# A change to a kernel

A Trainium2 kernel in raw Bass. Each change is traced through the code before it is run; then its result is given, and at the end why.

## The inputs

From the reference program:

~~~python
D_MODEL = 2048
BATCH = 1
SEQ = 256
DEPTH = 1
N_MIXERS = 3
D_FF = 4 * D_MODEL
D_PLE = 256
NORM_EPS = 1e-6
LN_EPS = 1e-5
NEG = -1e30
NSA_HEADS = 16
NSA_KV_HEADS = 4
NSA_HPG = NSA_HEADS // NSA_KV_HEADS
NSA_HEAD_DIM = D_MODEL // NSA_HEADS
NSA_CMP_LEN = 32
NSA_CMP_STRIDE = 16
NSA_CMP_HIDDEN = NSA_HEAD_DIM
NSA_SEL_LEN = 64
NSA_SEL_TOPK = 16
NSA_SEL_LOCAL = 2
NSA_WINDOW = 512
NSA_Q_BLOCK = 32
NSA_FORCE = 1e9
NSA_IN_WIDTH = NSA_HEADS * NSA_HEAD_DIM + 6 * NSA_KV_HEADS * NSA_HEAD_DIM + 3 * NSA_HEADS
CONV_WIDTH = 31
CONV_INNER = D_MODEL
GLA_HEADS = 4
GLA_DK = D_MODEL // 2 // GLA_HEADS
GLA_DV = D_MODEL // GLA_HEADS
GLA_GATE_RANK = 16
GLA_GATE_NORM = 16.0
GLA_CHUNK = 64
GLA_IN_WIDTH = 2 * GLA_HEADS * GLA_DK + 2 * GLA_HEADS * GLA_DV + GLA_GATE_RANK
MIX_WIDTH = D_MODEL
BLOCK = 128
EPS = 1e-6
SWA_HEADS = 16
SWA_KV_HEADS = 2
SWA_HEAD_DIM = 64
SWA_GROUP = SWA_HEADS // SWA_KV_HEADS
WINDOW = 128
REL_BUCKETS = 32
REL_MAX_DIST = 128
MLA_HEADS = 8
def setup_inputs(seed=0):
    out = dict(first_inputs(seed))
    for name, value in second_inputs(seed + 1).items():
        if name != "x":
            out[name + "_2"] = value
    return out
def setup_inputs(seed=0):
    import zlib
    import numpy as np
    out = dict(_drawn_inputs(seed))
    spreads = {}
    factors = {'norm_mix': 8.0,
     'norm_ffn': 3.435,
     'norm_ple': 200.0,
     'norm_final': 2.675,
     'nsa_cmp_pos_k': 8.0,
     'nsa_cmp_pos_v': 8.0,
     'b_mod_2': 3.643,
     'attn_norm_g_2': 8.0,
     'swa_sinks_2': 26.67,
     'rel_bias_2': 3.228,
     'mla_q_norm_g_2': 8.0,
     'mla_kv_norm_g_2': 8.0,
     'mlp_norm_g_2': 6.149,
     'final_norm_g_2': 21.9}
    for name, (base, spread) in spreads.items():
        noise = np.random.default_rng([zlib.crc32(name.encode()), seed]).standard_normal(out[name].shape)
        drawn = base * np.exp(spread * noise) if base else spread * noise
        out[name] = __import__('jax').numpy.asarray(drawn.astype(out[name].dtype))
    for name, factor in factors.items():
        out[name] = (out[name] * factor).astype(out[name].dtype)
    return out
~~~

## The kernel

This version passes the check below. Parts that the changes do not touch are left out, as marked.

~~~python
from contextlib import ExitStack, contextmanager
import concourse.bass as bass
from concourse import mybir
import numpy as np
F32 = mybir.dt.float32
F32R = mybir.dt.float32r
BF16 = mybir.dt.bfloat16
ALU = mybir.AluOpType
ACT = mybir.ActivationFunctionType
AX = mybir.AxisListType
P = 128
S = 256
D = 2048
T = S // P
KC = D // P
BANKS = KC // 2
NW = 512
NG = D // NW
# ... lines 19 to 24 left out
CMP_LEN, CMP_STRIDE = 32, 16
N_CMP = (S - CMP_LEN) // CMP_STRIDE + 1
CPAD = 32
SWA_HEADS, SWA_KV, SWA_D, WINDOW, BUCKETS = 16, 2, 64, 128, 32
MLA_HEADS, Q_RANK, KV_RANK, NOPE, ROPE, VD = 8, 384, 128, 128, 64, 128
QK = NOPE + ROPE
GT = 3 * P
# ... lines 32 to 35 left out
PARTS = 4
ROWS = P // PARTS
class Counts:
    def __init__(self):
        self.n, self.reg, self.per = {}, None, {}
    def at(self, sem, ahead=0):
        v = self.n.get(sem, 0) + ahead
        return self.reg * self.per[sem] + v if self.reg is not None and self.per.get(sem) else v
    def next(self, sem, k=1):
        self.n[sem] = self.n.get(sem, 0) + k
        return self.at(sem)
@contextmanager
def loop(engine, counts, trips, per):
    before = dict(counts.n)
# ... lines 50 to 53 left out
    moved = {s: v - before.get(s, 0) for s, v in counts.n.items() if v != before.get(s, 0)}
    assert moved == per, moved
    for s, k in per.items():
        counts.n[s] = before.get(s, 0) + k * trips
def program(nc, a):
    with ExitStack() as ctx:
        base = (nc.sbuf_base + 63) // 64 * 64
        cursor = [base]
        def place(name, shape, dt=F32, at=None):
            size = int(np.prod(shape[1:])) * (2 if dt == BF16 else 4)
            where = cursor[0] if at is None else at
            if at is None:
# ... lines 66 to 89 left out
        U = area(43008)
# ... lines 91 to 106 left out
        xn = place("xn", [P, T, D], at=U)
# ... lines 108 to 130 left out
        ident = place("ident", [P, P])
        flip = place("flip", [P, P])
# ... lines 133 to 145 left out
        affine = place("affine", [P, KC])
# ... lines 147 to 155 left out
        tmp = place("tmp", [P, 2, S], at=work)
        ps = ctx.enter_context(nc.psum_tensor("ps", [P, 8, 512], F32))
        modrow = place("modrow", [6 * KC, P], at=work + 4096)
        rows_scratch = nc.dram_tensor("modulation_rows", [6 * KC, P], F32).ap()
        scratch = nc.dram_tensor("bias_by_distance", [SWA_HEADS, 2, GT], F32R).ap()
        def sem(name):
            return ctx.enter_context(nc.semaphore(name))
# ... lines 163 to 170 left out
        x_first, w_first, c_landed, mix_landed, mix_turned, mix_col = sem("x_first"), sem("w_first"), sem("c_landed"), sem("mix_landed"), sem("mix_turned"), sem("mix_col")
        c_turned_in, c_col, in_squares, wide_ready, wide_turned, row_ready = sem("c_turned_in"), sem("c_col"), sem("in_squares"), sem("wide_ready"), sem("wide_turned"), sem("row_ready")
        c_spread, rows_landed, aux_landed, consts = sem("c_spread"), sem("rows_landed"), sem("aux_landed"), sem("consts")
        rows_turned, cols_ready, c_sigmoid, c_ready = sem("rows_turned"), sem("cols_ready"), sem("c_sigmoid"), sem("c_ready")
        bias_placed, bias_sum, bias_table, bias_stored = sem("bias_placed"), sem("bias_sum"), sem("bias_table"), sem("bias_stored")
        h_ready, squares, squares_v, mean_ready = sem("h_ready"), sem("squares"), sem("squares_v"), sem("mean_ready")
# ... lines 177 to 182 stand in the diff
        scaled_a, scaled_v, turned, x_upper, x_ready = sem("scaled_a"), sem("scaled_v"), sem("turned"), sem("x_upper"), sem("x_ready")
        mod_cols = sem("mod_cols")
        gain_landed, p_landed, p_turned, p_upper, p_ready = sem("gain_landed"), sem("p_landed"), sem("p_turned"), sem("p_upper"), sem("p_ready")
        pv_done = sem("pv_done")
        ple_gate = sem("ple_gate")
        mod_turned, mod_rows, mod_rows_stored, gain_row = sem("mod_turned"), sem("mod_rows"), sem("mod_rows_stored"), sem("gain_row")
# ... lines 189 to 222 left out
        HALVES = [(0, 2 * NW), (2 * NW, 2 * NW)]
        def slot_view(t, slot, k, n):
            return t[:, slot, 0:k * n].rearrange("p (k n) -> p k n", n=n)
        def std_steps(n):
            return [(0, 2, 0, n), (2, 2, 0, n)]
        def gate_view(t, g, branch):
# ... lines 229 to 234 stand in the diff
            return (1 + j // 2, j % 2) if kind == "nsa" else (1 + j % 2, j // 2)
        def late_scores(sb, kind):
            both = ps[:, sb + 1:sb + 3, :]
            if kind == "nsa":
                return both.rearrange("p b (h k) -> p (b h) k", k=S)
            return both.rearrange("p b (c k) -> p c b k", k=S)
        block = ctx.enter_context(nc.Block())
        @block.sync
        def _(sp):
# ... lines 244 to 250 left out
            def unit(src, K, N, frees=(lower_ready, 2)):
# ... lines 252 to 256 left out
                sp.dma_start(dst, src).then_inc(landed[slot], 16)
            def mod_unit(row, col):
# ... lines 259 to 262 left out
                src = w_mod[row, col].rearrange("(m b) (q n) -> b q m n", b=ROWS, q=PARTS)
                for m in range(PARTS):
                    sp.dma_start(modraw[:, slot, m * NW:(m + 1) * NW], src[:, :, m, :]).then_inc(mod_landed[slot], 16)
# ... lines 266 to 356 left out
            for t in range(T):
                for i, ready, count in ((2, out_v, 1), (0, out_a, 1), (1, out_a, 2), (3, out_v, 2)):
                    sp.wait_ge(ready, 2 * t + count)
# ... lines 360 to 363 left out
        def _(pool):
            c = Counts()
            def link(op):
                op.then_inc(pool_step, 1)
                pool.wait_ge(pool_step, c.next(pool_step))
            nc.gpsimd.memset(ident[:], 0.0)
            nc.gpsimd.memset(flip[:], 0.0)
# ... lines 371 to 375 left out
            nc.gpsimd.affine_select(out=flip[:], in_=flip[:], compare_op=ALU.not_equal, fill=1.0,
                                    base=-(P - 1), pattern=[[1, P]], channel_multiplier=1)
            link(nc.gpsimd.affine_select(out=ident[:], in_=ident[:], compare_op=ALU.not_equal, fill=1.0,
# ... lines 379 to 385 left out
            nc.gpsimd.tensor_copy(ident_b[:], ident[:]).then_inc(consts, 1)
# ... lines 387 to 393 left out
            nc.gpsimd.tensor_copy(flip_r[:], flip[:]).then_inc(bias_placed, 1)
# ... lines 395 to 415 left out
            for i in range(4):
                for part in range(2):
                    src = bass.AP(scratch.tensor, (8 * i + part) * GT, [[1, P], [2 * GT, 4], [1, 2 * P]])
                    pool.dma_start(toes[:, part, i], src).then_inc(toe_landed[i], 16)
            pool.wait_ge(pv_done, len(NSA_JOBS) + 4)
            for m, gain in ((2, gain1), (5, gain2)):
                src = bass.AP(rows_scratch.tensor, m * D, [[0, P], [1, D]])
                pool.dma_start(gain[:], src).then_inc(gain_row, 16)
# ... lines 424 to 426 left out
        def _(act):
            c = Counts()
            st = dict(unit=0, step=0)
            def link(op):
                op.then_inc(act_step, 1)
                act.wait_ge(act_step, c.next(act_step))
            def split(K, N, spec, first):
# ... lines 434 to 437 left out
                elif first or st["step"] == 1:
# ... lines 439 to 444 left out
                src = slot_view(raw, slot, K, N)[:, k0:k0 + nk, n0:n0 + nn]
                dst = slot_view(upper, st["step"] % SLOTS, nk, nn)
                nc.scalar.activation(dst, src, ACT.Copy).then_inc(upper_ready, 1)
# ... lines 448 to 521 left out
            def rescale(norms):
                for t in range(T):
                    if t:
                        act.wait_ge(scaled_v, 4 * norms)
                    nc.scalar.activation(h[:, t, :], h[:, t, :], ACT.Copy,
                                         scale=norm[:, 2, 2 + t:3 + t]).then_inc(h_rescaled, 1)
            def to_features(gain, shift=None, ahead=SLOTS, behind_scales=None, behind=None):
                if not behind:
                    act.wait_ge(rstd_ready, c.at(rstd_ready))
                b0 = 4 * ((st_groups() + 1) % 2)
                def scale(q):
                    nc.scalar.activation(xn[:, 0, q * NW:(q + 1) * NW], h[:, 0, q * NW:(q + 1) * NW], ACT.Copy,
                                         scale=norm[:, 2, 0:1]).then_inc(scaled_a, 1)
                if not behind:
                    scale(0)
                    scale(1)
                if behind_scales:
                    behind_scales()
                for b in range(BANKS):
                    if b in (1, 3) and not behind:
                        scale((b + 3) // 2)
# ... lines 543 to 550 stand in the diff
                            op = nc.scalar.activation(xs[:, k, 0, :], src, ACT.Identity, scale=gain[:, k:k + 1],
                                                      bias=shift[:, k:k + 1])
                    op.then_inc(x_upper, 1)
                    if b >= ahead:
                        split(4, NW, std_steps(NW)[b % 2], b % 2 == 0)
                    if behind and b in behind:
                        behind[b]()
            def st_groups():
                return c.n.get("groups", 0)
# ... lines 560 to 568 left out
            def tile_squares(t, half_):
                def f():
                    if t == 0:
                        if half_ == 0:
                            act.wait_ge(x_first, 16)
                        for i in range(2):
                            act.wait_ge(x_landed[2 * half_ + i], 16)
                    o = half_ * 2 * NW
                    nc.scalar.activation(summed[:].rearrange("p a s -> p (a s)"), h[:, t, o:o + 2 * NW], ACT.Square,
                                         accum_out=sumsq[:, t, half_:half_ + 1]).then_inc(in_squares, 1)
# ... lines 579 to 641 left out
            def job_exps(n, kind, scale):
                for t in range(T):
                    act.wait_ge(bias_ready, c.next(bias_ready))
                    for j in range(HPG):
# ... lines 646 to 651 left out
                        b, half_ = late_place(kind, j)
                        src = ps[:, sb, P * j:P * j + P] if t == 0 else ps[:, sb + b, S * half_:S * half_ + S]
                        o = P * HPG * t + w * j
                        col = HPG * t + j
                        op = nc.scalar.activation(prob[:, n % 2, o:o + w], src, ACT.Exp,
# ... lines 657 to 673 left out
            def attention(jobs, base, scale_of, after_first=None, ahead_of_last=0):
                for n in range(len(jobs) + 2):
# ... lines 676 to 686 left out
                    if n >= 2:
                        part = mix_parts(jobs, n - 2, base)
                        if part:
                            k, m, src = part
                            act.wait_ge(pv_done, base + n - 1)
                            nc.scalar.activation(xs[:, k:k + m, 0, :], src, ACT.Copy).then_inc(mix_upper, 1)
            SCALE = {"nsa": DH ** -0.5, "swa": 1.0, "mla": QK ** -0.5}
            attention(NSA_JOBS, 0, SCALE.get, compressed_turned)
# ... lines 695 to 703 left out
            def upper_pair(b, bank):
                act.wait_ge(turned, c.next(turned))
                for k in (2 * b, 2 * b + 1):
                    op = nc.scalar.activation(xs[:, k, 0, :], ps[:, bank, S * (k % 2):S * (k % 2) + S], ACT.Copy,
                                              scale=vcol[:, COL["ffn"] + k:COL["ffn"] + k + 1])
                op.then_inc(x_upper, 1)
            def tile_squares(t, half_):
                o = half_ * 2 * NW
                nc.scalar.activation(summed[:].rearrange("p a s -> p (a s)"), h[:, t, o:o + 2 * NW], ACT.Square,
                                     accum_out=sumsq[:, t, half_:half_ + 1]).then_inc(row_squares, 1)
                act.wait_ge(row_squares, c.next(row_squares))
            def raw_features():
                for s in range(8):
                    split(4, NW, std_steps(NW)[s % 2], s % 2 == 0)
                    if s == 2:
                        none(0)
                        bank = 4 * (st_groups() % 2) + 2
                    if s >= 4:
                        upper_pair(s - 4, bank + s % 2)
                for s in range(8):
                    split(4, NW, std_steps(NW)[s % 2], s % 2 == 0)
                    if s in (0, 1, 6, 7):
                        b = s + 4 if s < 2 else s
                        upper_pair(b, bank + b % 2)
# ... lines 728 to 785 left out
            def last_squares():
                junk = summed[:].rearrange("p a s -> p (a s)")
                def square_of(src, sums, t, sem_):
# ... lines 789 to 822 left out
            def heads_out(turn, dst, b, n):
                act.wait_ge(heads_turned, turn)
# ... lines 825 to 864 left out
            attention(LATE_JOBS, len(NSA_JOBS), SCALE.get,
# ... lines 866 to 870 left out
            to_features(affine[:], modcol[:, 3, :])
# ... lines 872 to 887 left out
        def _(dve):
            c = Counts()
            st = dict(unit=0, step=0, mod=0)
            def link(op):
                op.then_inc(dve_step, 1)
                dve.wait_ge(dve_step, c.next(dve_step))
            def split(K, N, spec, first):
# ... lines 895 to 898 left out
                src = slot_view(raw, slot, K, N)[:, k0:k0 + nk, n0:n0 + nn]
                up, low = (slot_view(x, st["step"] % SLOTS, nk, nn) for x in (upper, lower))
                nc.vector.tensor_tensor(low, src, up, ALU.subtract).then_inc(lower_ready, 1)
                st["step"] += 1
                c.next("steps")
            def add_mod(k):
                slot = st["mod"] % 2
                dve.wait_ge(mod_landed[slot], c.next(mod_landed[slot], 16 * PARTS))
                for m in range(PARTS):
# ... lines 908 to 912 left out
                    else:
                        op = nc.vector.scalar_tensor_tensor(modacc[:], w, s, modacc[:], ALU.mult, ALU.add)
# ... lines 915 to 917 left out
            def store_mod(m):
# ... lines 919 to 923 left out
                link(nc.vector.tensor_reduce(modsum[:].rearrange("p (i q) -> p i q", q=PARTS),
                                             ps[:, 2, :].rearrange("p (i b q) -> p i q b", b=ROWS, q=PARTS), AX.X, ALU.add))
                by_part = lambda v: v.rearrange("p (q i) -> p i q", q=PARTS)
                op = nc.vector.tensor_tensor(by_part(dst), modsum[:].rearrange("p (i q) -> p i q", q=PARTS), by_part(b), ALU.add)
# ... lines 928 to 931 left out
            def group(before=(), n=NW, mods=None, store=None, at=(3, 6), start=0):
                for s in range(start, 8):
# ... lines 934 to 936 left out
                    if s == 3 and store is not None:
                        store_mod(store)
                    if mods is not None and s in at:
# ... lines 940 to 945 left out
            def own_before():
                if c.n.get("groups", 0):
                    dve.wait_ge(evacuated, c.at("groups"))
            def columns_out(parity, dst):
                def f(ahead):
                    dve.wait_ge(half_copied, c.next(half_copied))
                    done(nc.vector.tensor_tensor(dst, ps[:, 4 * parity:4 * parity + 4, 0:S], half[:], ALU.add))
                return f
            def square(parity):
                def f(ahead):
                    dve.wait_ge(half_copied, c.next(half_copied))
                    done(nc.vector.tensor_tensor(summed[:], ps[:, 4 * parity:4 * parity + 4, 0:S], half[:], ALU.add))
# ... lines 958 to 969 left out
            def add_rows(parity, g, gain=None, row_scale=None):
                def f(ahead):
# ... lines 972 to 974 left out
                    if row_scale is not None:
                        for t in range(T):
                            op = nc.vector.scalar_tensor_tensor(hv[:, t], ps[:, 4 * parity + t, :], row_scale[:, t:t + 1], hv[:, t],
                                                                ALU.mult, ALU.add)
                        done(op)
                        return
                    if gain is None:
                        done(nc.vector.tensor_tensor(hv, rows_of(parity), hv, ALU.add))
# ... lines 983 to 986 left out
                    done(nc.vector.tensor_tensor(hv, sv, hv, ALU.add))
# ... lines 988 to 993 left out
            def square_piece(i, junk, sem_):
                o, n = PIECES[i]
                v = h[:, 1, o:o + n]
                nc.vector.tensor_tensor_reduce(junk[:, 0:n], v, v, 1.0, 0.0, ALU.mult, ALU.add,
# ... lines 998 to 1004 left out
            def mean(pieces):
                dve.wait_ge(squares, c.next(squares))
                nc.vector.tensor_reduce(norm[:, 0, 0:2], sumsq[:, :, 0:pieces], AX.X, ALU.add).then_inc(mean_ready, 1)
# ... lines 1008 to 1014 left out
            def scale_tile(shift=None, gain=None):
                for q in range(4):
                    nc.vector.tensor_scalar(xn[:, 1, q * NW:(q + 1) * NW], h[:, 1, q * NW:(q + 1) * NW],
                                            norm[:, 2, 1:2], None, ALU.mult).then_inc(scaled_v, 1)
                if shift is not None:
                    nc.vector.scalar_tensor_tensor(affine[:], shift[1], 1.0, gain, ALU.add, ALU.mult).then_inc(mod_cols, 1)
# ... lines 1021 to 1038 stand in the diff
                    if shift is not None:
                        dve.wait_ge(x_ready, c.at(x_ready, b + 1))
                    if b >= ahead:
                        split(4, NW, std_steps(NW)[b % 2], b % 2 == 0)
                    if behind and b in behind:
                        behind[b]()
                    if mods is not None and b in mods:
                        add_mod(mods[b])
                c.next(x_ready, BANKS)
            def mean_of(t):
                nc.vector.tensor_reduce(norm[:, 0, t:t + 1], sumsq[:, t, 0:len(PIECES)], AX.X, ALU.add).then_inc(mean_ready, 1)
# ... lines 1050 to 1052 left out
            def final_norm(gain, bank):
# ... lines 1054 to 1059 left out
                for t in range(T):
# ... lines 1061 to 1065 left out
                    link(nc.vector.tensor_tensor(sv, ps[:, bank + t, :], gain[:, o:o + n], ALU.mult))
                    nc.vector.tensor_tensor(hv, sv, hv, ALU.add).then_inc(tile_added, 1)
# ... lines 1068 to 1088 left out
            def input_factor(ahead):
                dve.wait_ge(in_squares, 2 * T)
                nc.vector.tensor_reduce(norm[:, 0, 0:2], sumsq[:, :, 0:2], AX.X, ALU.add).then_inc(mean_ready, 1)
# ... lines 1092 to 1094 left out
                for t in range(T):
                    op = nc.vector.tensor_scalar(rstd_wide[:, t, :], ident[:], 0.0, norm[:, 2, t:t + 1], ALU.mult, ALU.add)
# ... lines 1097 to 1109 left out
            def bias_table_out():
                dve.wait_ge(bias_flipped, 1)
                dve.wait_ge(bias_placed, 1)
                src = ps[0:SWA_HEADS, 4, P:2 * P]
                nc.vector.tensor_copy(table[:, 1, P:2 * P], src).then_inc(bias_upper, 1)
                dve.wait_ge(bias_upper, 1)
                nc.vector.tensor_tensor(table[:, 0, P:2 * P], src, table[:, 1, P:2 * P], ALU.subtract).then_inc(bias_table, 1)
# ... lines 1117 to 1150 left out
            def blocks(i, half_):
                def f(ahead):
                    src = heads[:, 16 + 4 * i:20 + 4 * i, :].rearrange("p g (m b) -> p g m b", b=CMP_STRIDE)
                    dst = blk[:, CMP_STRIDE * half_:CMP_STRIDE * (half_ + 1), 0:NSA_G * N_CMP].rearrange("p l (g n) -> p g n l", n=N_CMP)
                    o = COL["kv"[i]] + CMP_STRIDE * half_
                    for g in range(NSA_G):
                        op = nc.vector.tensor_tensor(dst[:, g], src[:, g, half_:half_ + N_CMP],
                                                     vcol[:, o:o + CMP_STRIDE].unsqueeze(1).to_broadcast([P, N_CMP, CMP_STRIDE]),
                                                     ALU.add)
                    if half_:
# ... lines 1161 to 1178 left out
            def gates_sum(ahead):
                dve.wait_ge(gate_half, 1)
                done(nc.vector.tensor_tensor(gsum[:, 1, :], ps[0:48, 4, 0:S], gsum[:, 0, :], ALU.add))
# ... lines 1182 to 1187 left out
            for t in range(T):
                for j in range(HPG):
                    src = ps[:, 6 + t, P * j:P * j + P].rearrange("p (g n) -> p g n", n=CPAD)[:, :, 0:N_CMP]
                    dst = cprob[:, t].rearrange("p (g j) n -> p g j n", g=NSA_G)[:, :, j, 0:N_CMP]
                    op = nc.vector.scalar_tensor_tensor(
                        dst, src, DH ** -0.5, cmask[:, 0, t].unsqueeze(1).to_broadcast([P, NSA_G, N_CMP]), ALU.mult, ALU.add)
# ... lines 1194 to 1199 left out
            def compressed_probs():
                dve.wait_ge(c_exp, 1)
                link(nc.vector.tensor_reduce(cstat[:, 1, :], flat, AX.X, ALU.add))
# ... lines 1203 to 1221 left out
            def mix_lower(jobs, n):
# ... lines 1223 to 1226 left out
                if kind == "swa":
                    k, w, src = 2 * i, 2, ps[:, 6 + i % 2, :].rearrange("p (c s) -> p c s", s=S)
                else:
                    k, w = (4 * i if kind == "nsa" else 8 + 4 * i), 4
                    src = ps[:, 6:8, :].rearrange("p b (c s) -> p (b c) s", s=S)
# ... lines 1232 to 1234 left out
            def maxima(job, m, t):
# ... lines 1236 to 1238 left out
                src = ps[:, sb, :].rearrange("p (h k) -> p h k", k=P) if t == 0 else late_scores(sb, kind)
# ... lines 1240 to 1243 left out
                if kind == "swa":
# ... lines 1245 to 1247 left out
                    nc.vector.tensor_tensor(stat[:, 4, par, HPG * t:HPG * t + HPG], sinks[:, heads_], minus,
                                            ALU.add).then_inc(sink_ready, 1)
# ... lines 1250 to 1309 left out
            def lower_pair(b, bank):
                dve.wait_ge(x_upper, c.next(x_upper))
# ... lines 1312 to 1315 left out
                op.then_inc(x_ready, 1)
                c.next(x_ready)
            def raw_features(p0, mods):
                bank = 4 * ((p0 + NG - 1) % 2) + 2
# ... lines 1320 to 1423 left out
            def mean_of_both():
# ... lines 1425 to 1427 left out
                nc.vector.scalar_tensor_tensor(norm[:, 0, 0:2], norm[:, 0, 2:4], EPS, norm[:, 0, 0:2], ALU.mult,
                                               ALU.add).then_inc(mean_ready, 1)
# ... lines 1430 to 1471 left out
            def latent_squares(t):
                def f(ahead):
# ... lines 1474 to 1476 left out
                    for i, (o, n) in enumerate(LATENTS):
                        op = nc.vector.tensor_tensor_reduce(half_flat[:, 0:n], tok[:, t, o:o + n], tok[:, t, o:o + n], 1.0, 0.0,
                                                            ALU.mult, ALU.add, norm[:, 0, 2 * i + t:2 * i + t + 1])
# ... lines 1480 to 1504 left out
            def rotate_second(x1, x2, o2, cos, sin, t1, t2):
                nc.vector.tensor_tensor(t1, x2, cos, ALU.mult)
                link(nc.vector.tensor_tensor(t2, x1, sin, ALU.mult))
                return nc.vector.tensor_tensor(o2, t1, t2, ALU.add)
# ... lines 1509 to 1518 left out
            def rotate_queries(t, half_):
# ... lines 1520 to 1522 left out
                if half_ == 0:
# ... lines 1524 to 1550 left out
            nc.vector.tensor_tensor(kn[:, 4, :], ps[:, 0, 0:S], half[:, 0, :], ALU.add).then_inc(kn_first, 1)
            dve.wait_ge(half_copied, c.next(half_copied))
            done(nc.vector.tensor_tensor(kn[:, 5:8, :], ps[:, 1:4, 0:S], half[:, 1:4, :], ALU.add))
# ... lines 1554 to 1557 left out
            shift = (modcol[:, 3, :], modcol[:, 4, :])
            project(gain1, first_step=SLOTS + 2, shift=shift, gain_cols=vcol[:, COL["mlp"]:COL["mlp"] + KC])
            to_features(None, shift)
# ... lines 1561 to 1564 left out
        def _(pe):
            c = Counts()
            st = dict(step=0)
            mm = nc.tensor.matmul
            def parity():
                return c.n.get("groups", 0) % 2
            def bank_free(p):
                if c.reg is not None or c.n.get("groups", 0) >= 2:
# ... lines 1573 to 1581 left out
            def rows(x, par, k, kk, up, low, first, last, tiles=range(T)):
                n = up.shape[-1]
                for t in tiles:
                    out = ps[:, 4 * par + t, 0:n]
                    xu, xl = (x[:, k, j, t * P:(t + 1) * P] for j in range(2))
                    mm(out, xu, up[:, kk, :], start=first, stop=False)
                    mm(out, xu, low[:, kk, :], start=False, stop=False)
                    op = mm(out, xl, up[:, kk, :], start=False, stop=last)
                return op
            def columns(x, par, s, up, low):
                for kk in range(2):
                    k = 2 * s + kk
                    both = x[:, k].rearrange("p j s -> p (j s)")
                    for f in range(4):
                        mm(ps[:, 4 * par + f, :], up[:, kk, f * P:(f + 1) * P], both, start=(k == 0), stop=False,
                           skip_group_check=True)
                for kk in range(2):
                    k = 2 * s + kk
                    for f in range(4):
                        op = mm(ps[:, 4 * par + f, 0:S], low[:, kk, f * P:(f + 1) * P], x[:, k, 0, :],
# ... lines 1602 to 1638 left out
            def group_raw(form, x):
                p = st["par"] = (st["par"] + 1) % 2
                b0 = 4 * (1 - p)
                c.next("groups")
                def turn(b):
                    if b == 0:
                        pe.wait_ge(x_first, 16)
                    else:
                        pe.wait_ge(x_landed[b // 2], 16)
                    for k in (2 * b, 2 * b + 1):
                        for t in range(T):
                            o = S * (k % 2) + t * P
                            op = nc.tensor.transpose(ps[:, b0 + b % 4, o:o + P], h[:, t, k * P:(k + 1) * P], ident[:])
                    op.then_inc(turned, 1)
                turn(0)
                keep_running(4)
                turn(1)
                turn_c()
                keep_running(1)
                for s in range(8):
                    pe.wait_ge(x_ready, s + 1)
                    up, low = step(2, NW)
                    form(x, p, s, up, low).then_inc(step_used, 1)
                    if s == 0:
                        pe.wait_ge(c_col, 1)
                    for b in (2, 3) if s == 0 else (s + 3,) if s < 5 else ():
                        turn(b)
# ... lines 1666 to 1686 stand in the diff
                    c.next("groups")
                for s in range(8):
# ... lines 1689 to 1694 stand in the diff
                pe.wait_ge(mod_added, wait)
                pe.wait_ge(evacuated, c.at("groups", before))
# ... lines 1697 to 1705 stand in the diff
            nc.tensor.transpose(ps[:, 1, 0:KC], vrow[0:KC, 0, :], ident[0:KC, 0:KC]).then_inc(mix_turned, 1)
            def turn_c():
                pe.wait_ge(c_spread, 1)
                nc.tensor.transpose(ps[:, 6, 0:PARTS * KC], vrow[0:PARTS * KC, 4, :],
                                    ident[0:PARTS * KC, 0:PARTS * KC]).then_inc(c_turned_in, 1)
            def turn_vectors():
                pe.wait_ge(wide_ready, 1)
                pe.wait_ge(evacuated, 1)
                for t in range(T):
                    op = nc.tensor.transpose(ps[:, 1, t * P:(t + 1) * P], rstd_wide[:, t, :], ident[:])
                op.then_inc(wide_turned, 1)
                pe.wait_ge(rows_landed, 16 * 9)
                for j, n in ((0, 84), (1, P), (2, CMP_LEN)):
                    op = nc.tensor.transpose(ps[:, 0, j * P:j * P + n], vrow[0:n, j, :], ident[0:n, 0:n])
# ... lines 1720 to 1727 left out
            def sums_and_bias():
                sum_mod(PARTS * KC)
                pe.wait_ge(aux_landed, 16 * 5)
                mm(ps[:, 4, 0:SWA_HEADS], onehot[:], relb[:], start=True, stop=True).then_inc(bias_sum, 1)
            def flip_bias():
                pe.wait_ge(bias_column, 1)
                mm(ps[0:SWA_HEADS, 4, P:2 * P], brow[:], flip[:], start=True, stop=True).then_inc(bias_flipped, 1)
# ... lines 1735 to 1739 left out
            def hidden_layer(i):
                pe.wait_ge(blk_ready, i + 1)
                for l in range(CMP_LEN):
                    r = slice(64 * (l % 2), 64 * (l % 2) + 64)
                    op = mm(ps[r, 2, 0:P], blk[:, l, :], raw_weights(UNITS[i][l // 16], l % 16),
# ... lines 1745 to 1747 left out
            def fold_hidden(i):
                def f():
                    pe.wait_ge(hidden_copied, i + 1)
                    out = ps[:, 2, P:P + NSA_G * N_CMP]
                    mm(out, hsum[:], ident[:, 0:NSA_G * N_CMP], start=True, stop=False)
                    mm(out, hsum[:], ident[:, 64:64 + NSA_G * N_CMP], start=False, stop=True).then_inc(hidden_folded, 1)
                return f
            def compressed_keys():
# ... lines 1756 to 1758 left out
                mm(ps[:, 3, 0:P], w, hid[:, :, 3 * CPAD:4 * CPAD], start=True, stop=True).then_inc(direct_used, 1)
            def compressed_scores():
                pe.wait_ge(cmp_stored, 1)
                for u in range(2):
                    for g in range(NSA_G):
                        op = mm(ps[CPAD * g:CPAD * g + CPAD, 6 + u, :], kcmp[:, g, :],
# ... lines 1765 to 1767 left out
            def turn_scores():
                pe.wait_ge(c_copied, 1)
                for t in range(T):
                    for j in range(HPG):
                        o = S * (j % 2) + t * P
                        op = nc.tensor.transpose(ps[:, 6 + t, P * j:P * j + P], crows[:, j // 2, o:o + P], ident[:])
                op.then_inc(c_scores, 1)
            def turn_gates():
                pe.wait_ge(gate_sum, 1)
                for t in range(T):
                    op = nc.tensor.transpose(ps[:, 5, P * t:P * t + 48], gsum[:, 0, t * P:(t + 1) * P], ident[0:48, 0:48])
# ... lines 1779 to 1784 left out
            for k in range(KC):
                mm(ps[0:48, 4, :], up[:, k, :], xs[:, k].rearrange("p j s -> p (j s)"), start=(k == 0), stop=False,
                   skip_group_check=True)
                op = mm(ps[0:48, 4, 0:S], low[:, k, :], xs[:, k, 0, :], start=False, stop=(k == KC - 1),
# ... lines 1789 to 1794 left out
            def compressed_values():
# ... lines 1796 to 1798 left out
                for g in range(NSA_G):
                    if g == 2:
                        pe.wait_ge(evacuated, c.at("groups"))
                    for j in range(HPG):
                        op = mm(ps[:, (6, 7, 0, 1)[g], j * DH:(j + 1) * DH], hid[:, g, (3 - j) * CPAD:(7 - j) * CPAD], w,
# ... lines 1804 to 1806 left out
            def score(n, kind, i, b):
# ... lines 1808 to 1810 left out
                for t in range(T):
# ... lines 1812 to 1817 left out
                    for j in range(HPG):
                        bank, half_ = late_place(kind, j)
                        outs.append(ps[:, sb, P * j:P * j + P] if t == 0 else ps[:, sb + bank, S * half_:S * half_ + S])
                    for j in range(HPG):
# ... lines 1822 to 1825 left out
                        if kind == "nsa":
                            op = mm(out, heads[:, hh, t * P:(t + 1) * P], heads[:, 24 + 4 * b + i, 0:w], start=first, stop=False,
                                    skip_group_check=True)
                        elif kind == "swa":
                            op = mm(out, qa[r, hh // 2, t * P:(t + 1) * P], ka[r, i // 2, hh % 2, 0:w], start=first, stop=False,
                                    skip_group_check=True)
                        else:
                            op = mm(out, qn[:, hh, t * P:(t + 1) * P], kn[:, hh, 0:w], start=first, stop=False,
                                    skip_group_check=True)
                    for j in range(HPG):
                        hh = HPG * i + j
                        r = slice(0, P) if t == 0 else slice(64 * (hh % 2), 64 * (hh % 2) + 64)
                        if kind == "mla":
                            op = mm(outs[j], qr[r, hh // 2, t * P:(t + 1) * P], kr[r, hh % 2, 0:w], start=False, stop=False,
                                    skip_group_check=True)
                    if kind == "swa":
                        for part in (1, 0):
                            if t == 0:
                                op = mm(ps[:, sb, :], flip_r[:], toes[:, part, i, :, P:S], start=False, stop=(part == 0),
# ... lines 1845 to 1847 left out
                            for b_ in range(2):
                                op = mm(ps[:, sb + 1 + b_, :], flip_r[:], pairs[:, b_], start=False, stop=(part == 0),
                                        skip_group_check=True)
                    if kind != "swa":
                        mask = causal_b[:].unsqueeze(1)
                        if t == 0:
                            op = mm(ps[:, sb, :], ident_b[:], mask.to_broadcast([P, 4, P]), start=False, stop=True, skip_group_check=True)
                        else:
                            for b_ in (1, 2):
                                out = ps[:, sb + b_, :].rearrange("p (h k) -> p h k", k=S)[:, :, P:S]
                                op = mm(out, ident_b[:], mask.to_broadcast([P, 2, P]), start=False, stop=True, skip_group_check=True)
                    op.then_inc(scores, 1)
            def turn_probs(n, kind):
# ... lines 1861 to 1866 left out
                for j in range(HPG):
                    bank, o = tb + j // 2, S * (j % 2)
                    p = prob[:, n % 2, :]
                    nc.tensor.transpose(ps[:, bank, o:o + P], p[:, P * j:P * j + P], ident[:])
                    nc.tensor.transpose(ps[:, bank, o + P:o + S], p[:, 512 + S * j:512 + S * j + P], ident[:])
                    op = nc.tensor.transpose(ps[:, tb + 2, P * j:P * j + P], p[:, 512 + S * j + P:512 + S * j + S], ident[:])
                op.then_inc(prob_turned, 1)
            def mix(n, kind, i, b):
# ... lines 1875 to 1877 left out
                if kind != "nsa" or not b:
                    if c.n.get(mix_ready, 0):
                        pe.wait_ge(mix_ready, c.at(mix_ready, -1 if kind == "swa" and i else 0))
                    c.next(mix_ready)
                for j in range(HPG):
# ... lines 1883 to 1892 left out
                    if kind == "nsa" and not b:
                        mm(out, vcmp[:, hh, :], cprobT[:, i, :], start=first, stop=False, skip_group_check=True)
                        first = False
                    mm(out, v[0], probT[:, n % 2, S * j:S * j + S], start=first, stop=False, skip_group_check=True)
                    op = mm(out[:, P:S], v[1], probT[:, n % 2, 1024 + P * j:1024 + P * j + P], start=False, stop=True,
# ... lines 1898 to 1945 left out
            def turn_raw(b):
                def f():
                    pe.wait_ge(evacuated, last_out if b >= 6 else last_out - 1 if b >= 4 else last_out - 2)
                    if b >= 2:
                        pe.wait_ge(x_ready, BANKS + b - 1)
# ... lines 1951 to 1954 left out
                    op.then_inc(turned, 1)
                return f
            def features_ready(s):
                pe.wait_ge(x_ready, BANKS + s + 1)
# ... lines 1959 to 2011 left out
            def turn_modulation():
                pe.wait_ge(mod_stored, 6)
                nc.tensor.transpose(ps[0:6 * KC, 2, 0:P], modcol[:].rearrange("p m k -> p (m k)"),
                                    ident[:]).then_inc(mod_turned, 1)
# ... lines 2016 to 2113 left out
def shape_constants():
    half_ = ROPE // 2
# ... lines 2116 to 2139 left out
~~~

## The check

Each version is built for the chip and then run in the instruction-level simulator with its race detector on. The run must end, and the outputs must be finite and agree with the reference within bounds. A version can fail by a data race, a semaphore race, a deadlock, NaN or inf, wrong values, a read of memory that it has not written, or a refusal by the build. The simulator fills memory that was never written with NaN and refuses most reads of bytes that still belong to an earlier tile. The race detector takes semaphore waits and drains, with what follows from them, as order. Queue order serves between TensorE's matmuls and transposes, except in the row-tile case below; on another engine it does not order a compute instruction's write after an earlier compute instruction's read, whatever the distance. It also counts as data races, when nothing orders them, two engines on one PSUM bank and 32-partition quadrant, reads included; two matmuls from different row tiles of one tiling mode into one bank and quadrant; and two Pool instructions in which different Q7 cores both read or both write the same 16 partitions, the cores being counted from each operand's start partition. A wait on an engine's compute instruction covers its earlier compute instructions. Most reads of SBUF or PSUM bytes last written under another tensor's name are refused, padding included.

## Change 1, to the kernel above

~~~diff
--- before.py
+++ after.py
@@ -177,6 +177,7 @@
         rms_ready, rstd_ready = sem("rms_ready"), sem("rstd_ready")
         h_squared, gained, h_rescaled = sem("h_squared"), sem("gained"), sem("h_rescaled")
         row_squares, row_scales = sem("row_squares"), sem("row_scales")
+        first_upper, first_shifted = sem("first_upper"), sem("first_shifted")
         tile_summed, embed_out = sem("tile_summed"), sem("embed_out")
         tile_done, tile_added, early_squares, pregained = sem("tile_done"), sem("tile_added"), sem("early_squares"), sem("pregained")
         out_a, out_v = sem("out_a"), sem("out_v")
@@ -229,6 +230,8 @@
             return gates[:, t, :].rearrange("p (h b) -> p h b", b=3)[:, HPG * g:HPG * g + HPG, branch]
         NSA_JOBS = [("nsa", g, b) for g in range(NSA_G) for b in range(2)]
         LATE_JOBS = [("swa", i, 0) for i in range(4)] + [("mla", i, 0) for i in range(2)]
+        def crossed_place(k):
+            return (k, 0) if k < 2 else ((k // 2 + 1) % 4, k % 2)
         def banks_of(kind):
             return (3, 0) if kind == "nsa" else (0, 3)
         def late_place(kind, j):
@@ -543,8 +546,14 @@
                     if b == 0 and shift is not None:
                         act.wait_ge(mod_cols, c.next(mod_cols))
                     act.wait_ge(turned, c.next(turned))
+                    if b == 1 and shift is not None:
+                        act.wait_ge(first_shifted, c.next(first_shifted))
                     for k in (2 * b, 2 * b + 1):
-                        src = ps[:, b0 + b % 4, S * (k % 2):S * (k % 2) + S]
+                        bank, half_ = (b % 4, k % 2) if shift is None else crossed_place(k)
+                        src = ps[:, b0 + bank, S * half_:S * half_ + S]
+                        if k == 1 and shift is not None:
+                            op.then_inc(first_upper, 1)
+                            act.wait_ge(first_shifted, c.next(first_shifted))
                         if shift is None:
                             op = nc.scalar.activation(xs[:, k, 0, :], src, ACT.Copy, scale=gain[:, k:k + 1])
                         else:
@@ -1021,18 +1030,30 @@
                     dve.wait_ge(mod_cols, c.next(mod_cols))
             def to_features(gain, shift=None, ahead=SLOTS - 1, mods=None, behind=None):
                 b0 = 4 * ((c.n.get("groups", 0) + 1) % 2)
+                def shifted(k):
+                    bank, half_ = crossed_place(k)
+                    return nc.vector.tensor_scalar(tmp[:, k % 2, :], ps[:, b0 + bank, S * half_:S * half_ + S], affine[:, k:k + 1],
+                                                   shift[0][:, k:k + 1], ALU.mult, ALU.add)
                 for b in range(BANKS):
-                    dve.wait_ge(x_upper, c.next(x_upper))
-                    for k in (2 * b, 2 * b + 1):
-                        src = ps[:, b0 + b % 4, S * (k % 2):S * (k % 2) + S]
-                        if shift is None:
+                    if shift is None:
+                        dve.wait_ge(x_upper, c.next(x_upper))
+                        for k in (2 * b, 2 * b + 1):
+                            src = ps[:, b0 + b % 4, S * (k % 2):S * (k % 2) + S]
                             op = nc.vector.scalar_tensor_tensor(xs[:, k, 1, :], src, gain[:, k:k + 1], xs[:, k, 0, :],
                                                                 ALU.mult, ALU.subtract)
-                        else:
-                            op = nc.vector.tensor_scalar(tmp[:, k % 2, :], src, affine[:, k:k + 1],
-                                                         shift[0][:, k:k + 1], ALU.mult, ALU.add)
+                    elif b == 0:
+                        dve.wait_ge(turned, c.at(x_ready, 1))
+                        shifted(1).then_inc(first_shifted, 1)
+                        dve.wait_ge(first_upper, c.next(first_upper))
+                        shifted(0).then_inc(first_shifted, 1)
+                        dve.wait_ge(first_shifted, c.next(first_shifted, 2))
+                        dve.wait_ge(x_upper, c.next(x_upper))
+                    else:
+                        dve.wait_ge(x_upper, c.next(x_upper))
+                        for k in (2 * b, 2 * b + 1):
+                            op = shifted(k)
+                        link(op)
                     if shift is not None:
-                        link(op)
                         op = nc.vector.tensor_tensor(xs[:, 2 * b:2 * b + 2, 1, :], tmp[:], xs[:, 2 * b:2 * b + 2, 0, :],
                                                      ALU.subtract)
                     op.then_inc(x_ready, 1)
@@ -1666,21 +1687,24 @@
             def group_turned(form, norms, filler=None):
                 p = st["par"] = (st["par"] + 1) % 2
                 b0 = 4 * (1 - p)
+                keep_running({3: 32, 4: 20}.get(norms, 0), 4 * p + 3)
                 if filler is None:
                     if c.n.get("groups", 0):
                         pe.wait_ge(evacuated, c.at("groups"))
                     c.next("groups")
                 scaled = 4 * (norms - 2)
+                crossed = norms >= 3
                 def turn(b):
                     if b % 2 == 0:
                         pe.wait_ge(scaled_a, scaled + b // 2 + 1)
                         pe.wait_ge(scaled_v, scaled + b // 2 + 1)
                     for k in (2 * b, 2 * b + 1):
                         for t in range(T):
-                            o = S * (k % 2) + t * P
-                            op = nc.tensor.transpose(ps[:, b0 + b % 4, o:o + P], xn[:, t, k * P:(k + 1) * P], ident[:])
+                            bank, half_ = crossed_place(k) if crossed else (b % 4, k % 2)
+                            o = S * half_ + t * P
+                            op = nc.tensor.transpose(ps[:, b0 + bank, o:o + P], xn[:, t, k * P:(k + 1) * P], ident[:])
                     op.then_inc(turned, 1)
-                for b in range(4):
+                for b in range(3 if crossed else 4):
                     turn(b)
                 if filler:
                     filler()
@@ -1689,6 +1713,8 @@
                     pe.wait_ge(x_ready, BANKS * norms + s + 1)
                     up, low = step(2, NW)
                     form(xs, p, s, up, low).then_inc(step_used, 1)
+                    if crossed and s == 0:
+                        turn(3)
                     if s + 4 < BANKS:
                         turn(s + 4)
             def sum_mod(wait, before=-1):
@@ -1697,9 +1723,9 @@
                 for i in range(PARTS):
                     op = nc.tensor.transpose(ps[:, 2, i * P:(i + 1) * P], modacc[:, i * P:(i + 1) * P], ident[:])
                 op.then_inc(mod_summed, 1)
-            def keep_running(count):
+            def keep_running(count, bank=3):
                 for _ in range(count):
-                    mm(ps[:, 3, 0:P], flip[:], ident[:], start=True, stop=True)
+                    mm(ps[:, bank, 0:P], flip[:], ident[:], start=True, stop=True)
             pe.wait_ge(consts, 1)
             keep_running(1)
             pe.wait_ge(mix_landed, 16)
~~~

### Trace

1. The diff, hunk by hunk.
 - Two semaphores, `first_upper` and `first_shifted`.
 - `crossed_place(k)`, a map from feature chunk k to (bank, half).
 - ACT `to_features`: source banks taken from the map when `shift` is given, an increment of `first_upper`, two waits on `first_shifted`.
 - DVE `to_features`: helper `shifted`, a new b = 0 path that writes `tmp` and reads PSUM before `x_upper`; `link` moved into the b > 0 branch.
 - PE `group_turned`: `keep_running` into bank `4 * p + 3`, crossed transposes for norms >= 3, `turn(3)` moved behind step 0.
 - `keep_running` gains a bank argument.

2. The map. k = 0 gives (0,0) and k = 1 gives (1,0). k = 2,3 give bank 2, k = 4,5 bank 3, k = 6,7 bank 0, k = 8,9 bank 1, k = 10,11 bank 2, k = 12,13 bank 3, k = 14,15 bank 0. Halves are k % 2 from k = 2 on. All three engines use the same function, and the offset `S * half_ + t * P` ends at 512 at most, so each output stays in its bank.

3. Does a transpose overwrite a bank still being read? `turn(0..2)` fill banks 0 to 3 relative to b0. At s = 0, PE has waited for `x_ready` at `BANKS * norms + 1`, so b = 0 is finished: banks 0 and 1 are both free. Then `turn(3)` writes bank 0 and `turn(4)` bank 1. At s = 1, `turn(5)` writes bank 2, whose chunks 2,3 ended with `x_ready` +2. At s = 2, `turn(6)` writes bank 3 after +3. At s = 3, `turn(7)` rewrites bank 0 after +4, which is the end of b = 3, the reader of chunks 6,7. The last trip s = 7 turns nothing. Every reuse is covered, because `x_ready` is raised by DVE after it waited for `x_upper` of the same b.

4. Do ACT and DVE meet in one bank at b = 0? ACT waits for `turned`, then reads bank 0 for k = 0. DVE, after its own wait on `turned`, reads bank 1 in `shifted(1)`. The Trainium skill's PSUM page makes two engines on one bank and quadrant an error even when both only read, so the exchange matters. ACT runs `op.then_inc(first_upper, 1)` on the k = 0 activation, waits `first_shifted` 1, then reads bank 1; DVE waits `first_upper` 1, then reads bank 0. The two swap only after completion.
 At b = 1 ACT waits `first_shifted` 2 and reads bank 2, while PE at that time may write bank 3. DVE reads bank 2 only after `x_upper`. No overlap is left.

5. Counts. Per call ACT takes `first_shifted` 1 (at k = 1) and 2 (at b = 1); DVE raises it twice and advances its counter by 2. A second call gives 3 and 4. `first_upper` gets 1 per call on both sides. Each semaphore has one incrementing engine, and its increments follow the exchange. `op` at k = 1 is the k = 0 activation, which exists by then; the k = 1 operation keeps `x_upper`.

6. Is `dve.wait_ge(turned, c.at(x_ready, 1))` the right number? `turned` rises once per turn, eight per norm; `x_ready` also rises eight per norm, and both `to_features` and `lower_pair` advance DVE's count accordingly. At norms = 3 that is 24 + 1, which is the increment of `turn(0)`. The retained `c.at(x_ready, b + 1)` wait needs the same base, and PE waits `BANKS * norms + s + 1` for it, so the base is confirmed.

7. `tmp` at b = 0. Slots 1 then 0 are written, and DVE waits for `first_shifted` at 2 before the subtraction reads them; this stands in for the removed `link`. `xs` of ACT is covered by `x_upper`, whose k = 1 wait covers k = 0. Write after read: the b = 0 subtraction carries `x_ready`, and DVE waits for it before b = 1 writes `tmp` again; the same wait ends the previous call at b = 7.
 `affine` was awaited through `mod_cols` at the end of `scale_tile`.
 Could an aliased area at `work` still be in use, now that the first write precedes `x_upper`? `turned` brings in PE's earlier work and ACT's scaling up to two pieces. `modrow` starts at work + 4096, and `tmp` is 2048 bytes, so that pair does not meet. Other placements there are left out.

8. Can the move of `turn(3)` deadlock? ACT needs it at b = 3; PE reaches it after step 0, which needs `x_ready` for b = 0 and the weights of step 0. Those are split ahead, since ACT and DVE first split inside the loop at b = SLOTS - 1 at the earliest. ACT's `scale(2)` runs at b = 1, so `turn(4)` at s = 0, which asks for scaled + 3, is supplied without chunk 6. `turn(2)` already waited for scaled + 2, covering columns up to 1024, which `turn(3)` reads. No cycle.

9. `keep_running` before the `evacuated` wait is the boldest write: 32 or 20 matmuls into bank 4p + 3. Who may still read that bank? The immediately preceding group has parity 1 - p, so its outputs lie in the other four banks. The group before that, on parity p, is a row group, and row groups use only banks 4p and 4p + 1. Feature chunks of norm 2 were read by the time PE passed `x_ready` for its s = 7.
 `store_mod` and `turn_modulation` use bank 2, never 3 or 7. Attention banks were consumed in the first projection group at the latest, through the mixing waits. `final_norm` reads `bank + t` for t < 2; the printed call site is missing, but a group base gives offsets 0 and 1.
 The results are never read. For the column form the group itself starts with `start=(k == 0)` on each bank, which overwrites; for the row form bank 4p + 3 is untouched. For these 128-row matmuls, PE against PE is served by queue order.

10. Operands: `flip` and `ident` are placed at the cursor, are fp32 and were written under their own names; the same pair was multiplied before. `tensor_scalar` with one PSUM input and two fp32 pointer scalars has the form used before. Closing over `keep_running` before its definition is harmless, since it is called later.

11. Do crossed banks and `shift` always go together? Norms 0 and 1 are the raw forms, norm 2 lacks a shift, and norms 3 and 4 are the two modulated ones, with the printed final call `to_features(affine[:], modcol[:, 3, :])`. The calls for norms 2 and 3 are left out, but `scaled = 4 * (norms - 2)` fits this order.

12. Weighing. The exchange at b = 0 is closed by `first_upper` and `first_shifted`, and bank reuse by `x_ready`. The riskiest new access is `keep_running` on bank 4p + 3 ahead of `pe.wait_ge(evacuated, c.at("groups"))`; row groups use only banks 4p and 4p + 1, which closes it. Some doubt stays with hidden readers of that bank and hidden aliases at `work`. The forecast is that the version passes.

Verdict before the run: it passes the check (chance of passing: 80 in 100).

### Result

The version passed the check. It also gave the right result on a Trainium2 chip.

## Why change 1 passed

A near version failed with a data race:

~~~text
PsumBankConflict: PSUM bank conflict (core 0): Activation READ(ps) and the earlier PE WRITE(ps) both use PSUM bank 0, partitions 0-31, and nothing orders them: the earlier instruction is PE instruction #6196 and engine Activation is only synchronized with PE instructions through #6194.
Prior Instruction I-13354 :  PE Matmult out=[dt.float32@ps_set+384:[[4096, 128], [1, 128]]] in=[dt.float32@ident_102_set:[[128, 128], [1, 128]], dt.float32@xn_78_set+2304:[[4096, 128], [1, 128]]] start_tensor_calc=True stop_tensor_calc=True is_transpose=True tile_size=(128, 128) tile_position=(0, 0) 
[cut]
~~~

From that version to this one (the hunks that bear on the fault; 3 others are left out):

~~~diff
--- before.py
+++ after.py
@@ -231,4 +231,6 @@
         NSA_JOBS = [("nsa", g, b) for g in range(NSA_G) for b in range(2)]
         LATE_JOBS = [("swa", i, 0) for i in range(4)] + [("mla", i, 0) for i in range(2)]
+        def crossed_place(k):
+            return (k, 0) if k < 2 else ((k // 2 + 1) % 4, k % 2)
         def banks_of(kind):
             return (3, 0) if kind == "nsa" else (0, 3)
@@ -548,5 +550,5 @@
                         act.wait_ge(first_shifted, c.next(first_shifted))
                     for k in (2 * b, 2 * b + 1):
-                        bank, half_ = (b % 4, k % 2) if shift is None or b >= 2 else (k % 2, k // 2)
+                        bank, half_ = (b % 4, k % 2) if shift is None else crossed_place(k)
                         src = ps[:, b0 + bank, S * half_:S * half_ + S]
                         if k == 1 and shift is not None:
@@ -1699,9 +1701,9 @@
                     for k in (2 * b, 2 * b + 1):
                         for t in range(T):
-                            bank, half_ = (k % 2, k // 2) if crossed and b < 2 else (b % 4, k % 2)
+                            bank, half_ = crossed_place(k) if crossed else (b % 4, k % 2)
                             o = S * half_ + t * P
                             op = nc.tensor.transpose(ps[:, b0 + bank, o:o + P], xn[:, t, k * P:(k + 1) * P], ident[:])
                     op.then_inc(turned, 1)
-                for b in range(4):
+                for b in range(3 if crossed else 4):
                     turn(b)
                 if filler:
@@ -1712,7 +1714,7 @@
                     up, low = step(2, NW)
                     form(xs, p, s, up, low).then_inc(step_used, 1)
+                    if crossed and s == 0:
+                        turn(3)
                     if s + 4 < BANKS:
-                        if crossed and s == 0:
-                            pe.wait_ge(x_ready, BANKS * norms + 2)
                         turn(s + 4)
             def sum_mod(wait, before=-1):
~~~

The most delicate place is the start of a modulated norm, where DVE and ACT share two banks while PE goes on turning. `return (k, 0) if k < 2 else ((k // 2 + 1) % 4, k % 2)` puts chunks 0 and 1 in banks 0 and 1 and sends chunks 2 and 3 to bank 2. So `turn(1)` and `turn(2)`, issued with no wait on the readers, touch only banks 2 and 3. Chunk 6 returns to bank 0 in `turn(3)`, which now follows `pe.wait_ge(x_ready, BANKS * norms + s + 1)` at s = 0. ACT and DVE swap banks through `first_upper` and `first_shifted`.

The near version used `(k % 2, k // 2) if crossed and b < 2`, putting chunk 2 in half 1 of bank 0. Its message fits: output `ps_set+384` is bank 0, half 1, second tile; `xn_78_set+2304` is 2048 + 256, so tile 1, chunk 2. The ACT read of bank 0 was ordered only up to #6194, likely the last transpose of `turn(0)`; #6196 belongs to `turn(1)`. The deciding rule, from the message and the Trainium skill's PSUM page, is that two engines on one bank and quadrant conflict even on different columns.

The trace in hindsight. The forecast was right. Steps 2 to 4 decided it: the map, the reuse waits and the swap at b = 0. Step 4 says what PE may write during b = 1, but does not spell out that `turn(1)` stays off banks 0 and 1 during b = 0; steps 2 and 3 give the numbers for it.

Step 7 is false in "ACT's scaling up to two pieces": the first `turned` follows `scaled + b // 2 + 1` with b = 0, one piece.

Step 8's weights "split ahead" and step 11's unprinted calls are inferred. The pass settles the doubts about hidden readers and aliases for this check's run.

To carry over. When a change lets two engines read transposed chunks from neighbouring PSUM banks early, list the bank of every transpose that may still be issued before the readers signal; writing the other half of a bank being read is a conflict.
